# A change to a kernel

A Trainium2 kernel in raw Bass. Each change is traced through the code before it is run; then its result is given, and at the end why.

## The inputs

From the reference program:

~~~python
D_MODEL = 1024
BATCH = 1
SEQ = 256
DEPTH = 2
SC_GROUPS = 8
SC_WIDTH = 512
SC_WIDTH_CONV = 3
CF_GROUPS = 8
CF_WIDTH = 512
CF_WIDTH_CONV = 31
EV_IN = 3 * SC_WIDTH + 2 * CF_WIDTH
EV_OUT_IN = SC_WIDTH + CF_WIDTH
LRU_HEADS = 8
LRU_WIDTH = 512
LRU_BLOCK = LRU_WIDTH // LRU_HEADS
LRU_CONV = 4
LRU_C = 8.0
DIL_PATTERNS = ((128, 1), (512, 4), (2048, 16))
N_DIL_GROUPS = len(DIL_PATTERNS)
DIL_HEADS = 4
DIL_HEAD_DIM = 64
DIL_OUT = DIL_HEADS * DIL_HEAD_DIM
DIL_QKV = N_DIL_GROUPS * DIL_OUT
ATTN_BLOCK = 128
OD_IN = 2 * LRU_WIDTH + 3 * DIL_QKV
OD_OUT_IN = LRU_WIDTH + DIL_OUT
D_FF = 2816
FFN_CONV = 3
N_EVEN = (DEPTH + 1) // 2
N_ODD = DEPTH // 2
EPS = 1e-6
MIX_WIDTH = D_MODEL
POOL_WIDTH = MIX_WIDTH // 2
POOL_WINDOWS = (2, 4, 8, 16)
POOL_GROUPS = len(POOL_WINDOWS)
POOL_GC = POOL_WIDTH // POOL_GROUPS
N_HEADS = 4
QK_NOPE = 128
QK_ROPE = 64
V_HEAD = 128
QK_HEAD = QK_NOPE + QK_ROPE
MLA_WIDTH = N_HEADS * V_HEAD
Q_LORA = 384
KV_LORA = 256
Q_BLOCK = 128
def setup_inputs(seed=0):
    out = dict(first_inputs(seed))
    for name, value in second_inputs(seed + 1).items():
        if name != "x":
            out[name + "_2"] = value
    return out
def setup_inputs(seed=0):
    import zlib
    import numpy as np
    out = dict(_drawn_inputs(seed))
    spreads = {}
    factors = {'ev_cf_conv_b': 4.728,
     'ev_cf_ln_b': 8.0,
     'od_lru_conv_b': 3.863,
     'od_lru_ba': 32.679,
     'od_lru_bx': 8.0,
     'od_q_norm_g': 8.0,
     'od_k_norm_g': 8.0,
     'ffn_conv_b': 8.0,
     'ada_b_2': 6.86,
     'ffn1_norm_2': 8.0,
     'mix_norm_2': 6.043,
     'pool_scale_2': 6.293,
     'q_a_norm_2': 8.0,
     'kv_a_norm_2': 8.0,
     'ffn2_norm_2': 8.0}
    for name, (base, spread) in spreads.items():
        noise = np.random.default_rng([zlib.crc32(name.encode()), seed]).standard_normal(out[name].shape)
        drawn = base * np.exp(spread * noise) if base else spread * noise
        out[name] = __import__('jax').numpy.asarray(drawn.astype(out[name].dtype))
    for name, factor in factors.items():
        out[name] = (out[name] * factor).astype(out[name].dtype)
    return out
~~~

## The kernel

This version passes the check below. Parts that the changes do not touch are left out, as marked.

~~~python
from contextlib import ExitStack
import concourse.bass as bass
from concourse import mybir
F32 = mybir.dt.float32
F32R = mybir.dt.float32r
BF16 = mybir.dt.bfloat16
I32 = mybir.dt.int32
ALU = mybir.AluOpType
ACT = mybir.ActivationFunctionType
AX = mybir.AxisListType
P = 128
D = 1024
S = 256
KD = D // P
F = 2816
FB = 256
NFB = F // FB
EPS = 1e-6
RW = S + 2
# ... lines 20 to 64 left out
def place_params():
    cols, groups, used = {}, [[]], 0
# ... lines 67 to 75 left out
        cols[e[0]] = g * P + P - free[g]
# ... lines 77 to 133 left out
class Steps:
# ... lines 135 to 142 left out
    def link(self, ins):
        self.wait(self.mark(ins))
def stream():
    base, n = {}, 0
    for name, k in ([("ev_in", 10), ("ev_out", 4), ("ffn0", 33), ("od_in", 13), ("od_out", 4), ("ffn1", 33)]
                    + [(f"{s}{l}", k) for l in range(2) for s, k in
                       (("fa", 33), ("w_in", 5), ("q_b", 2), ("kv_b", 1), ("w_out", 4), ("fb", 33))]):
# ... lines 150 to 152 left out
U0, NUNITS = stream()
FFNS = ["ffn0", "ffn1", "fa0", "fb0", "fa1", "fb1"]
UNIT_SIZE = {}
for _l in range(2):
    UNIT_SIZE[U0[f"w_in{_l}"] + 2] = KD * 192
    UNIT_SIZE[U0[f"q_b{_l}"]] = UNIT_SIZE[U0[f"q_b{_l}"] + 1] = 3 * 384
for _i in range(4):
    UNIT_SIZE[U0["od_out"] + _i] = 6 * 256
QK_BANK = [4, 5, 6, 2, 7, 3]
EV_ORDER = [6, 8, 7, 9, 0, 1, 2, 3, 4, 5]
EV_BANK = {3: 0, 4: 1, 5: 6, 6: 4, 7: 5, 8: 2, 9: 3}
OD_ORDER = list(range(13))
W_ORDER = [2, 3, 4, 0, 1]
# ... lines 166 to 175 stand in the diff
ADA_FROM = dict(zip(ADA_GAP, ADA_SUMS))
ADA, ADA_AT, _a = {}, {}, 0
for (_ffn, _k), _name in zip(ADA_SUMS.items(), ADA_GAP):
    assert ADA_GAP[_name] == _k
    ADA_AT[_ffn] = ADA[_name] = _a
    _a += _k
assert _a == N_ADA
N_PAR = len(param_rows()) + 2
TWO_PI = 6.283185307179586
def two_pi_parts():
    import math
    parts, rest = [], TWO_PI
# ... lines 188 to 193 left out
def build(nc, A, const, out):
    ctx = ExitStack()
    with ctx:
        def sb(name, shape, dt=F32):
            return ctx.enter_context(nc.sbuf_tensor(name, shape, dt))
        def sem(name):
            return ctx.enter_context(nc.semaphore(name))
        raw = sb("raw", [P, RAW, UNIT])
        wh = sb("wh", [P, SPL, UNIT], F32R)
        wl = sb("wl", [P, SPL, UNIT], F32R)
        ada = sb("ada", [P, ADA_RING, D])
        X = sb("X", [P, KD, S])
        HP = sb("HP", [P, KD, 2, S], F32R)
        HH, HL = HP[:, :, 0, :], HP[:, :, 1, :]
        T = sb("T", [P, KD, S])
        Z = sb("Z", [P, 6720])
        WK = sb("WK", [P, 4608])
        FX = sb("FX", [P, KD * RW], F32R)
        XH = FX[:].rearrange("p (k s) -> p k s", s=RW)
        XL = sb("XL", [P, KD, S], F32R)
        FP = [FX[:, KD * RW - 1024:], FX[:, 0:1024]]
        FH = [f[:, 0:512].rearrange("p (k s) -> p k s", s=S) for f in FP]
        FL = [f[:, 512:1024].rearrange("p (k s) -> p k s", s=S) for f in FP]
# ... lines 217 to 223 stand in the diff
        CN = sb("CN", [P, NCONST])
        GM = sb("GM", [P, 6, KD])
        HG = sb("HG", [P, 4, KD])
        CA = sb("CA", [P, KD])
        SM = sb("SM", [P, 48])
        COS = sb("COS", [P, S])
        SIN = sb("SIN", [P, S])
        RT = sb("RT", [P, 512])
        RS = sb("RS", [P, 512])
        ZB = sb("ZB", [P, P], BF16)
        PW = sb("PW", [P, 4, P])
        PX = WK[:, 4096:4608].rearrange("p (t c) -> p t c", c=P)
        PS = ctx.enter_context(nc.psum_tensor("PS", [P, 8, 512], F32))
        def bank(i, a=0, n=512, rows=slice(0, P)):
            return PS[rows, i, a:a + n]
        def banks(i, n):
            return PS[:, i:i + n, :].rearrange("p b c -> p (b c)")
# ... lines 241 to 245 left out
        def cols(t, a, n, w=S):
            return t[:, a:a + n * w].rearrange("p (t s) -> p t s", s=w)
        def pairs(ap, w=S):
            return ap.rearrange("p (t s) -> p t s", s=w)
        def over(ap, n):
            return ap.unsqueeze(1).to_broadcast([ap.shape[0], n, ap.shape[1]])
# ... lines 252 to 260 left out
        w_used = sem("w_used")
# ... lines 262 to 271 left out
        t_ready = sem("t_ready")
        hh_ready, h_ready = sem("hh_ready"), sem("h_ready")
# ... lines 274 to 285 left out
        def ev(name):
            if name not in events:
                events[name] = sem("ev_" + name)
            return events[name]
        EV = {"U": 0, "V": 1144, "A": 2168, "B": 3192, "C": 4216, "P": 5240}
        OD = {"Q": 0, "K": 1536, "V": 3072, "X": 4608, "G": 5644}
        ML = {"C": 0, "KX": 1280, "QN": 1536, "QR": 2560, "KN": 3072, "KR": 4096, "V": 4352, "U": 5632}
# ... lines 293 to 461 left out
        def _(pe):
            mm = pe.matmul
            H, F = (HH, HL), (FH, FL)
            def raw_unit(n, dst, shift, first=None, between=None, narrow=P):
                w = weights(n, KD)
                rows = (P, narrow)
                width = RW if shift else S
                v = 4 * NORMS.index(first) if first else 0
                for m in range(2):
                    if m and first in ADA_GAP and first[0] == "f":
                        pe.wait_ge(ada_taken, list(ADA_GAP).index(first) + 1)
                    for k in range(KD):
                        if first and m == 0 and k % 2 == 0:
                            pe.wait_ge(hr_ready, v + k // 2 + 1)
                        for a in (0, 1):
                            mm(bank(dst + m, 0, width, slice(0, rows[m])), lhsT=w(a, k, m * P, rows[m]), rhs=XH[:, k, 0:width],
                               start=k == 0 and a == 0, stop=False, skip_group_check=True)
                if first:
                    between()
                for m in range(2):
                    for k in range(KD):
                        if first and m == 0 and k % 2 == 0:
                            pe.wait_ge(lr_ready, v + k // 2 + 1)
                        last = mm(bank(dst + m, 0, S, slice(0, rows[m])), lhsT=w(0, k, m * P, rows[m]), rhs=XL[:, k, :], start=False,
                                  stop=k == KD - 1, skip_group_check=True)
                last.then_inc(w_used, 1)
            def product(dst, lhs, rhs, k_tiles, first=True, fill=None):
# ... lines 489 to 491 left out
                for i, (k, a, b) in enumerate(order):
                    if fill and k % 2 == 0 and a == 0:
                        pe.wait_ge((hh_ready, h_ready)[b], FILL[fill] + k // 2 + 1)
# ... lines 495 to 497 left out
            def paired(bk, lhs, k_tiles, fill=None):
                if fill:
                    for k in range(k_tiles):
                        if k % 2 == 0:
                            pe.wait_ge(hh_ready, FILL[fill] + k // 2 + 1)
# ... lines 503 to 505 left out
                    for k in range(k_tiles):
                        if k % 2 == 0:
                            pe.wait_ge(h_ready, FILL[fill] + k // 2 + 1)
# ... lines 509 to 534 left out
            def ada_turn(name, bk):
                pe.wait_ge(ada_taken, list(ADA_GAP).index(name) + 1)
# ... lines 537 to 539 left out
            def norm(name):
                v = NORMS.index(name)
                for c in range(4):
                    pe.wait_ge(sq_sum, 4 * v + c + 1)
                    last = mm(bank(7, 0, S), lhsT=cn("ones"), rhs=cols(WK, 0, KD)[:, 2 * c, :],
                              start=c == 0, stop=c == 3)
                last.then_inc(stat, 1)
            def project(n, bk, k_tiles=KD, fill=None, token=False, narrow=P):
                w = weights(n, k_tiles)
                for m in range(2):
                    if token:
                        last = product(bank(bk, m * S, S), lambda p, k: H[p][:, k, m * P:(m + 1) * P],
                                       lambda p, k: w(p, k, 0, 256), k_tiles)
                    else:
                        c = narrow if m else P
                        last = product(bank(bk, m * S, S, slice(0, c)), lambda p, k: w(p, k, m * P, c),
                                       lambda p, k: H[p][:, k, :], k_tiles, fill=None if m else fill)
                last.then_inc(w_used, 1)
            def half_unit(n, bk, fill, second):
                w = weights(n, KD)
                for m in range(2):
                    for k in range(4 * second, 4 * second + 4):
                        if m == 0 and k % 2 == 0:
                            pe.wait_ge(h_ready, FILL[fill] + k // 2 + 1)
# ... lines 564 to 566 left out
                if second:
                    last.then_inc(w_used, 1)
            def ffn(f, name):
                n0, fb = U0[FFNS[f]], f * NFB
                shift = name not in ("ffn0", "ffn1")
                def wide(n, bk, off=0, fill=None):
# ... lines 573 to 575 left out
                    last.then_inc(w_used, 1)
                def down(n, par, j, off=0, ends=False, begins=False):
                    w = weights(n, 2, off)
                    pe.wait_ge(fl_ready, j + (fb + 2))
# ... lines 580 to 586 left out
                    last.then_inc(w_used, 1)
# ... lines 588 to 592 left out
                pe.wait_ge(root, NORMS.index(name) + 1)
                raw_unit(n0 + 1, 6, shift)
                pe.wait_ge(g_sum, fb + 1)
                raw_unit(n0 + 2, 4, shift)
                pe.wait_ge(u_sum, fb + 1)
                raw_unit(n0 + 3, 6, shift)
                down(n0 + 4, 0, 0, begins=True)
                def block(j, b, off=0):
                    pe.wait_ge(g_sum, j + fb)
# ... lines 602 to 604 left out
                    pe.wait_ge(u_sum, j + fb)
# ... lines 606 to 611 left out
                if name in ADA_GAP:
                    pe.wait_ge(g_sum, fb + NFB)
# ... lines 614 to 695 left out
            for second in (False, True):
                for u in range(3):
                    half_unit(U0["ev_out"] + u, u, "y_ev", second)
            project(U0["ev_out"] + 3, 3)
# ... lines 700 to 705 left out
            for u in range(3, 13):
                pe.wait_ge(z_out, 9 + {3: 1, 4: 1, 5: 3, 6: 3}.get(u, u - 3))
                project(U0["od_in"] + u, (u - 3) % 4, fill="mix1" if u == 3 else None, token=u >= 10)
# ... lines 709 to 723 left out
                if u == 11:
# ... lines 725 to 729 left out
                    for i, b in enumerate(QK_BANK):
                        mm(bank(b), lhsT=AR[0:12, i * P:(i + 1) * P], rhs=RS[0:12, :], start=True,
# ... lines 732 to 746 left out
            values(1)
            turn(2)
            spin(4, 6)
            values(2)
            for u in range(4):
                project(U0["od_out"] + u, u, k_tiles=6, fill="y_od" if u == 0 else None)
            ffn(1, "ffn1")
            for l in range(2):
                ffn(2 + 2 * l, f"fa{l}")
                n0 = U0[f"w_in{l}"]
                raw_unit(n0, 5, True, first=f"w{l}", between=lambda: norm(f"w{l}"))
# ... lines 758 to 766 stand in the diff
                            for t in range(k):
                                last = mm(bank(7, c, S), lhsT=cn("ones"), rhs=cols(WK, 0, 5)[:, a + t, :],
                                          start=t == 0, stop=t == k - 1)
                        last.then_inc(ev("mq_stat"), 1)
                ada_sum_rows(f"w{l}", 2)
                for i in range(2):
                    w = weights(U0[f"q_b{l}"] + i, 3)
                    if i == 0:
                        pe.wait_ge(h_ready, FILL[f"cqn{l}"] + 1)
                    hq = lambda p, k: H[p][:, k, :]
                    if i == 1:
                        pe.wait_ge(ada_taken, list(ADA_GAP).index(f"w{l}") + 1)
# ... lines 779 to 781 left out
                    last.then_inc(w_used, 1)
                w = weights(U0[f"kv_b{l}"], 2)
                pe.wait_ge(ev("pool_in"), 2 * l + 2)
# ... lines 785 to 792 left out
                last.then_inc(w_used, 1)
                pe.wait_ge(ev("q_out"), 3 * l + 3)
                pe.wait_ge(ada_out, ADA[f"w{l}"] + ADA_GAP[f"w{l}"])
                mm(bank(6), lhsT=cn("rot"), rhs=Z[:, ML["QR"]:ML["QR"] + 512], start=True, stop=True)
                mm(bank(0, 0, S), lhsT=cn("krdup", 64), rhs=Z[0:64, ML["KX"]:ML["KX"] + S], start=True, stop=True)
                mm(bank(0, S, S), lhsT=cn("krrot", 64), rhs=Z[0:64, ML["KX"]:ML["KX"] + S], start=True,
# ... lines 799 to 801 left out
                for g in range(4):
                    last = mm(bank(1 + g // 2, (g % 2) * S, S), lhsT=PW[:, g, :],
                              rhs=cols(WK, 2176, 4)[:, g, :], start=True, stop=True)
# ... lines 805 to 811 left out
                n0, fill = U0[f"w_out{l}"], f"yw{l}"
# ... lines 813 to 817 left out
                half_unit(n0, 4, fill, False)
                values(0)
                half_unit(n0 + 1, 5, fill, False)
                turn(1)
                spin(3, 7)
                values(1)
                half_unit(n0 + 2, 6, fill, False)
                for u in range(3):
                    half_unit(n0 + u, 4 + u, fill, True)
                project(n0 + 3, 7)
                ffn(3 + 2 * l, f"fb{l}")
            norm("final")
            for b in range(NB):
# ... lines 831 to 837 stand in the diff
        def _(act):
            A_ = act.activation
            act.dma_start(CN[:, 0:NFIRST], const[:, 0:NFIRST]).then_inc(const_in, 16)
            act.dma_start(AR[0:KD, 640:768], A["mix_norm_g"][0].rearrange("(t p) -> t p", p=P)).then_inc(mixn_in, 16)
            act.dma_start(RS[:, S:2 * S].bitcast(I32), A["positions_2"].to_broadcast([P, S])).then_inc(pos_in, 16)
            def hi(n, off=0):
                if n >= NUNITS:
                    return
                act.wait_ge(raw_in[n % RAW], 16 * (n // RAW + 1) + 16 * (6 // RAW) * off)
                if n >= SPL:
                    act.wait_ge(w_used, n - SPL + 1 + 6 * off)
                for dst, src in parts_of(n):
                    last = A_(dst(wh), src, ACT.Copy)
                last.then_inc(hi_done, 1)
            def raw(name, c, gain, shift=None, after=None):
                act.wait_ge(x_ready, 4 * NORMS.index(name) + c + 1)
                if after is not None and c == 2:
                    act.wait_ge(w_used, after)
                if gain is not None:
                    if shift is not None and c in (0, 2):
                        A_(XH[:, 2 * c:2 * c + 4, S:RW], SH[:, shift, 2 * c:2 * c + 4, :], ACT.Copy)
                    for t in (2 * c, 2 * c + 1):
                        last = A_(XH[:, t, 0:S], X[:, t, :], ACT.Copy, scale=gain(t))
                    last.then_inc(hr_ready, 1)
                for i in {0: (0,), 1: (1,), 2: (), 3: (2, 3)}[c]:
                    A_(cols(WK, 0, KD)[:, 2 * i:2 * i + 2, :], X[:, 2 * i:2 * i + 2, :], ACT.Square).then_inc(sq_ready, 1)
            def ada_take(name, bk):
                act.wait_ge(ada_rows, list(ADA_GAP).index(name) + 1)
                A_(AR[0:4, :].rearrange("p (h c) -> p h c", h=2), PS[0:4, bk:bk + 2, :], ACT.Copy).then_inc(ada_taken, 1)
            def norm(name, shift=None, deferred=None):
                v = NORMS.index(name)
                if deferred is not None:
# ... lines 870 to 875 stand in the diff
                        if shift is None:
                            A_(HH[:, 2 * c:2 * c + 2, :], T[:, 2 * c:2 * c + 2, :], ACT.Copy).then_inc(hh_ready, 1)
                        else:
                            for t in (2 * c, 2 * c + 1):
                                last = A_(HH[:, t, :], T[:, t, :], ACT.Identity, bias=MOD[:, shift + t:shift + t + 1])
                            last.then_inc(hh_ready, 1)
                return lambda: half(0), lambda: half(2)
            def fill(chunks, ready):
                for c in chunks:
                    ready(c)
                    A_(HH[:, 2 * c:2 * c + 2, :], T[:, 2 * c:2 * c + 2, :], ACT.Copy).then_inc(hh_ready, 1)
            def out_units(n0, name, gain, shift=None):
                for u in range(4):
                    if u < 3:
                        hi(n0 + u + 3)
                    raw(name, u, gain, shift)
            def ffn(f, chain):
                n0, fb, conv = U0[FFNS[f]], f * NFB, f < 2
                def part(j, par, ng, nu, nd, off=0, mid=None):
                    C = WK[:, par * 512:(par + 1) * 512]
                    G = WK[:, 1024 + par * 512:1536 + par * 512]
                    E = WK[:, 2048 + par * 512:2560 + par * 512]
                    act.wait_ge(w_used, ng + 1 + 6 * off)
                    if not (isinstance(j, int) and j == 0):
                        act.wait_ge(f_ready, j + fb)
                    start = isinstance(j, int) and j < 2
                    if not start:
                        A_(pairs(E), PS[:, 4:6, S:], ACT.Copy).then_inc(g_copy, 1)
                    if conv:
                        act.wait_ge(g_sum, j + (fb + 1))
                        for m in range(2):
                            c = PCOL[f"fcw{f}"] + 2 * 22 + m
                            b = PCOL[f"fcb{f}"] + m
                            last = A_(C[:, m * S:(m + 1) * S], E[:, m * S:(m + 1) * S], ACT.Identity,
                                      scale=PR[:, bass.ds(2 * j + c, 1)], bias=PR[:, bass.ds(2 * j + b, 1)])
                        last.then_inc(g_first, 1)
                    hi(ng + 3, off)
                    if conv:
                        act.wait_ge(g_tap, 4 * j + (4 * fb + 4))
                    else:
                        act.wait_ge(g_sum, j + (fb + 1))
                    if start and not conv:
                        for m in range(2):
                            last = A_(C[:, m * S:(m + 1) * S], C[:, m * S:(m + 1) * S], ACT.Silu,
                                      bias=BI[:, 4 * j + m:4 * j + m + 1])
# ... lines 921 to 923 left out
                    act.wait_ge(w_used, nu + 1 + 6 * off)
                    if not (isinstance(j, int) and j == 0):
                        act.wait_ge(fl_ready, j + fb)
                    if not start:
                        A_(pairs(G), PS[:, 6:8, S:], ACT.Copy).then_inc(u_copy, 1)
# ... lines 929 to 931 left out
                    act.wait_ge(f_ready, j + (fb + 2))
                    if isinstance(j, int) and j == 0:
                        A_(TF[0], pairs(G), ACT.Copy).then_inc(fh_ready, 1)
                    else:
                        A_(FP[par][:, 0:512], G, ACT.Copy).then_inc(fh_ready, 1)
# ... lines 937 to 947 left out
            def softmax(st, l, rounds):
# ... lines 949 to 958 left out
                def turned(r):
# ... lines 960 to 964 left out
                    A_(WK[:, rd["PT"]:rd["PT"] + n], banks(rd["pt"], rd["ns"])[:, 0:n],
                       ACT.Copy).then_inc(ev(st + "_turned"), 1)
# ... lines 967 to 974 left out
            first, second = norm("mix0")
            first()
            def diag(i):
# ... lines 978 to 980 left out
                A_(DG[:, i % DIAGS, :], cn("ident"), ACT.Copy, scale=pc("cfw", 4 * k + t)).then_inc(ev("cf_diag"), 1)
            n0 = U0["ev_in"]
            for u in range(8):
                act.wait_ge(w_used, n0 + u + 1)
# ... lines 985 to 997 left out
                elif u < 6:
                    A_(Z[:, EV["B"] + 512 * (u - 4):][:, 0:512], b, ACT.Copy).then_inc(z_out, 1)
                else:
                    A_(Z[:, EV["C"] + 512 * (u - 6):][:, 0:512], b, ACT.Copy).then_inc(z_out, 1)
# ... lines 1002 to 1025 left out
            A_(RT[:, 0:S], bank(7, 0, S), ACT.Sqrt, scale=1.0 / CF, bias=cn("eps")).then_inc(ev("ln_root"), 1)
# ... lines 1027 to 1029 left out
            for t in range(4):
                A_(T[:, 4 + t, :], cols(Z, EV["A"], 4)[:, t, :], ACT.Silu, scale=pc("lng", t),
                   bias=pc("lnb", t)).then_inc(ev("y_cf"), 1)
# ... lines 1033 to 1037 left out
            first, second = norm("mix1", deferred=U0["od_in"] + 2)
            n0 = U0["od_in"]
            def lru_tanh(t):
# ... lines 1041 to 1043 left out
                A_(WK[:, 1024 + t * S:1024 + (t + 1) * S], bank(b, S, S), ACT.Tanh, scale=0.5,
                   bias=SM[:, 4 + t:5 + t]).then_inc(ev("lru_tanh"), 1)
            def lru_decay(t):
                act.wait_ge(ev("lru_tanh"), t + 1)
                A_(T[:, 4 + t, :], T[:, 4 + t, :], ACT.Tanh, scale=SM[:, 8 + t:9 + t],
                   bias=SM[:, 8 + t:9 + t]).then_inc(ev("lru_decay"), 1)
            for u in range(13):
                act.wait_ge(w_used, n0 + u + 1)
# ... lines 1052 to 1061 left out
                elif u < 10:
# ... lines 1063 to 1065 left out
                    A_(Z[:, OD["Q"] + 512 * i:][:, 0:512], b, ACT.Copy).then_inc(ev("qk_out"), 1)
# ... lines 1067 to 1069 left out
                else:
                    A_(cols(Z, OD["V"], 2, QKV)[:, :, 256 * (u - 10):256 * (u - 9)], pairs(b),
                       ACT.Copy).then_inc(z_out, 1)
                if u == 10:
                    act.wait_ge(ev("qk_stat"), 6)
                    A_(RT[0:12, :], bank(7, rows=slice(0, 12)), ACT.Sqrt, bias=cn("eps", 12)).then_inc(ev("qk_root"), 1)
# ... lines 1076 to 1088 left out
            def taken(r):
# ... lines 1090 to 1093 left out
                A_(T[:, 4 + t:4 + t + n, rd["b"] * P:(rd["b"] + 1) * P],
                   PS[:, 7, t * P:(t + n) * P].rearrange("p (t s) -> p t s", s=P), ACT.Copy).then_inc(ev("dil_taken"), 1)
# ... lines 1096 to 1107 left out
                else:
                    act.wait_ge(ev("dil_taken"), 3)
            fill(range(3), ready)
            out_units(U0["od_out"], "ffn1", lambda t: pc("ffnn1", t))
            ffn(1, norm("ffn1", deferred=U0["ffn1"] + 2))
            for l in range(2):
                m0 = 72 * l
                gain = lambda i: lambda t: GM[:, 3 * l + i, t:t + 1]
                for c in range(4):
                    if c == 2:
                        ada_take(f"fa{l}", 5)
                    raw(f"fa{l}", c, gain(0), 3 * l, after=U0[("ffn1", "fb0")[l]] + 33)
# ... lines 1120 to 1130 stand in the diff
                            z = Z[:, ML["C"] + 512 * u + m * S:][:, 0:S]
                            last = A_(z, z, ACT.Identity, bias=BI[:, 2 * u + m:2 * u + m + 1])
# ... lines 1133 to 1139 stand in the diff
                        A_(z, z, ACT.Identity, bias=BI[:, 4:5]).then_inc(ev("mq_out"), 1)
                        act.wait_ge(ev("mq_out"), 3 * l + 3)
# ... lines 1142 to 1159 stand in the diff
                A_(Z[:, ML["QN"]:ML["QN"] + 512], bank(0), ACT.Copy).then_inc(ev("q_out"), 1)
                hi(nq + 3)
                act.wait_ge(w_used, nq + 2)
                A_(Z[:, ML["QN"] + 512:ML["QN"] + 1024], bank(2), ACT.Copy).then_inc(ev("q_out"), 1)
                A_(Z[:, ML["QR"]:ML["QR"] + 512], bank(1), ACT.Copy).then_inc(ev("q_out"), 1)
                hi(nq + 4)
                act.wait_ge(w_used, nq + 3)
                for b in range(NB):
                    A_(Z[:, ML["V"] + 512 * b:][:, 0:512], bank(5 + 2 * b), ACT.Copy).then_inc(ev("v_out"), 1)
                hi(nq + 5)
                rounds = latent_rounds()
                exps, turned = softmax("mla", l, rounds)
                def taken(r):
                    rd = rounds[r]
                    act.wait_ge(ev("mla_o"), 2 * l + r + 1)
                    A_(T[:, 4:8, r * P:(r + 1) * P], pairs(bank(rd["o"]), P), ACT.Copy).then_inc(ev("mla_taken"), 1)
# ... lines 1176 to 1180 left out
                fill((0, 1), ready)
# ... lines 1182 to 1187 left out
                fill((2, 3), ready)
                out_units(U0[f"w_out{l}"], f"fb{l}", gain(2), 3 * l + 2)
                ffn(3 + 2 * l, norm(f"fb{l}", shift=m0 + 48, deferred=U0[f"fb{l}"] + 2))
            for c in range(4):
                raw("final", c, None)
            norm("final")
            for b in range(NB):
                act.wait_ge(ev("out_turned"), 2 * b + 1)
                A_(Z[:, b * D:b * D + 512], bank(2 * b), ACT.Copy).then_inc(ev("o_sb"), 1)
                act.wait_ge(ev("out_turned"), 2 * b + 2)
                A_(Z[:, b * D + 512:(b + 1) * D], bank(2 * b + 1), ACT.Copy).then_inc(ev("o_sb"), 1)
        @block.vector
        def _(dve):
            own = Steps(dve, dv)
            tt, ts, stt = dve.tensor_tensor, dve.tensor_scalar, dve.scalar_tensor_tensor
            def lo(n, off=0):
                if n >= NUNITS:
                    return
                dve.wait_ge(hi_done, n + 1 + 6 * off)
                for dst, src in parts_of(n):
                    last = tt(dst(wl), src, dst(wh).bitcast(F32), ALU.subtract)
                last.then_inc(split_done, 1)
            def ada_read(name, bk=6):
                at, n = ADA[name], ADA_GAP[name]
                dve.wait_ge(ada_used, list(ADA_GAP).index(name) + 1)
                m = MOD[:, KD * at:KD * (at + n)].rearrange("p (v t) -> p v t", t=KD)
                tt(m, bank(bk, 0, 4 * KD).rearrange("p (t v) -> p v t", v=4)[:, 0:n, :], m, ALU.add).then_inc(ada_out, n)
            def raw_lo(name, c, gain):
                at = 4 * NORMS.index(name) + c + 1
                dve.wait_ge(hr_ready, at)
                dve.wait_ge(x_ready, at)
                for t in (2 * c, 2 * c + 1):
                    last = stt(XL[:, t, :], X[:, t, :], gain(t), XH[:, t, 0:S].bitcast(F32), ALU.mult, ALU.subtract)
                last.then_inc(lr_ready, 1)
            def norm(name, gain, shift=None, deferred=None, before=None):
                v = NORMS.index(name)
                if name != "final":
                    raw_lo(name, 3, gain)
                if before is not None:
                    lo(before)
                if deferred is not None:
# ... lines 1229 to 1234 stand in the diff
                        last = stt(T[:, t, :], X[:, t, :], gain(t), RS[:, 0:S], ALU.mult, ALU.mult)
# ... lines 1236 to 1242 stand in the diff
                    else:
                        for t in (2 * c, 2 * c + 1):
                            last = stt(HL[:, t, :], T[:, t, :], MOD[:, shift + t:shift + t + 1],
                                       HH[:, t, :].bitcast(F32), ALU.add, ALU.subtract)
                        last.then_inc(h_ready, 1)
                if name == "final":
                    for c in range(4):
                        chunk(c)
                    return
                def half(c):
                    chunk(c)
                    chunk(c + 1)
                    rest(c)
                    rest(c + 1)
                return lambda: half(0), lambda: half(2)
            def fill(name, chunks, ready):
                for c in chunks:
                    ready(c)
                    dve.wait_ge(hh_ready, FILL[name] + c + 1)
                    tt(HL[:, 2 * c:2 * c + 2, :], T[:, 2 * c:2 * c + 2, :], HH[:, 2 * c:2 * c + 2, :].bitcast(F32),
                       ALU.subtract).then_inc(h_ready, 1)
            def residual(i, gate, bk):
                if gate is None:
                    x = X[:, 2 * i:2 * i + 2, :]
                    tt(x, pairs(bank(bk)), x, ALU.add).then_inc(x_ready, 1)
                    return
                for t in (2 * i, 2 * i + 1):
                    last = stt(X[:, t, :], bank(bk, (t % 2) * S, S), gate(t), X[:, t, :], ALU.mult, ALU.add)
                last.then_inc(x_ready, 1)
            def out_units(n0, name, gain, gate=None, first=0):
                for u in range(4):
                    dve.wait_ge(w_used, n0 + u + 1)
                    residual(u, gate, first + u)
                    if 0 < u < 3:
                        raw_lo(name, u - 1, gain)
                    if u < 3:
                        lo(n0 + u + 3)
                    if u == 2:
                        raw_lo(name, 2, gain)
            def ada_step(at, at_z, off, k):
# ... lines 1283 to 1287 left out
                else:
                    dve.wait_ge(ada_sum, KD * off + step)
                    ins = stt(total, w, CA[:, k:k + 1], total, ALU.mult, ALU.add)
                ins.then_inc(ada_sum, 1)
            def ffn(f, name, gain, gate=None, chain=None, at_end=None):
                n0, fb, conv = U0[FFNS[f]], f * NFB, f < 2
                fc = f * (NFB - 2) - 1
                sums = ADA_SUMS.get(FFNS[f], 0)
                def part(j, par, ng, nu, nd, off=0, ks=(), mid=None):
# ... lines 1297 to 1300 left out
                    C = WK[:, par * 512:(par + 1) * 512]
# ... lines 1302 to 1304 left out
                    if start:
                        dve.wait_ge(w_used, ng + 1)
# ... lines 1307 to 1310 left out
                    else:
                        dve.wait_ge(g_copy, j + fc)
                        tt(pairs(E if conv else C), PS[:, 4:6, 0:S], pairs(E), ALU.add).then_inc(g_sum, 1)
                    if conv:
                        dve.wait_ge(g_first, j + (fb + 1))
                        for k in (1, 0):
                            d = 2 - k
                            for m in range(2):
                                w = PCOL[f"fcw{f}"] + k * 22 + m
                                if k == 0:
                                    dve.wait_ge(g_tap, 4 * j + (4 * fb + m + 1))
# ... lines 1322 to 1326 left out
                    if start:
                        dve.wait_ge(w_used, nu + 1)
# ... lines 1329 to 1332 left out
                    else:
                        dve.wait_ge(u_copy, j + fc)
                        tt(pairs(G), PS[:, 6:8, 0:S], pairs(G), ALU.add).then_inc(u_sum, 1)
                    dve.wait_ge(g_act, j + (fb + 1))
                    dve.wait_ge(u_sum, j + (fb + 1))
# ... lines 1338 to 1348 left out
                    dve.wait_ge(fh_ready, j + (fb + 1))
                    if isinstance(j, int) and j == 0:
                        tt(TF[1], pairs(G), TF[0].bitcast(F32), ALU.subtract).then_inc(fl_ready, 1)
# ... lines 1352 to 1368 left out
                for i in range(4):
                    if i < 3:
                        dve.wait_ge(acc, 3 * f + i + 1)
                    else:
                        dve.wait_ge(w_used, n0 + 33)
# ... lines 1374 to 1442 left out
            for i in range(4):
                dve.wait_ge(ev("x_turned"), i + 1)
                dve.tensor_copy(X[:, 2 * i:2 * i + 2, :], pairs(bank(i))).then_inc(x_ready, 1)
# ... lines 1446 to 1450 left out
            first, second = norm("mix0", mixn0, before=1, deferred=2)
# ... lines 1452 to 1462 left out
            U = cols(Z, EV["U"], 4, 30 + S)
            V = cols(Z, EV["V"], 4)
            own.mark(dve.memset(U[:, :, 0:30], 0.0))
            padded = own.mark(dve.memset(cols(Z, EV["P"], 4, 2 + S)[:, :, 0:2], 0.0))
            for u, dst in enumerate((Z[:, EV["A"]:EV["A"] + 512], WK[:, 0:512], Z[:, EV["A"] + 512:EV["A"] + 1024])):
                dve.wait_ge(w_used, n0 + u + 1)
                b = (0, 4, 2)[u]
                tt(pairs(dst), PS[:, b:b + 2, 0:S], over(RS[:, 0:S], 2), ALU.mult).then_inc(z_out, 1)
# ... lines 1471 to 1498 left out
            stt(e, lam, -1.0, lam, ALU.mult, ALU.max).then_inc(ev("lam_abs"), 1)
# ... lines 1500 to 1527 left out
            dve.wait_ge(w_used, n0 + 10)
# ... lines 1529 to 1534 left out
            C = cols(Z, EV["C"], 4)
# ... lines 1536 to 1544 left out
            for t in range(4):
                own.wait(marks[-4 + t])
                tt(T[:, t, :], C[:, t, :], cols(Z, EV["B"], 4)[:, t, :], ALU.mult).then_inc(ev("y_sc"), 1)
            dve.wait_ge(ev("cf_tap"), len(pe_taps))
            for i in range(2):
                v = V[:, 2 * i:2 * i + 2, :]
                tt(v, v, pairs(bank(4 + i)), ALU.add).then_inc(ev("cf_conv"), 1)
            dve.wait_ge(ev("ln_sum"), 1)
            Dv = cols(Z, EV["A"], 4)
            stt(Dv, over(bank(7, 0, S), 4), -1.0 / CF, V, ALU.mult, ALU.add).then_inc(ev("ln_diff"), 1)
# ... lines 1555 to 1563 left out
            tt(Dv, Dv, over(RS[:, 0:S], 4), ALU.mult).then_inc(ev("ln_normed"), 1)
# ... lines 1565 to 1570 left out
            first, second = norm("mix1", mixn1, deferred=U0["od_in"] + 2, before=U0["od_in"] + 1)
# ... lines 1572 to 1575 left out
            for u, dst in enumerate(dsts):
                dve.wait_ge(w_used, n0 + u + 1)
                b = (0, 4, 2)[u]
                tt(dst, PS[:, b:b + 2, 0:S], over(RS[:, 0:S], 2), ALU.mult).then_inc(z_out, 1)
# ... lines 1580 to 1611 left out
            lo(n0 + 9)
            own.mark(stt(TI, TI, 1.0, XC, ALU.add, ALU.mult))
            dve.wait_ge(ev("lru_sqrt"), 1)
            own.link(tt(SQ, SQ, Q, ALU.mult))
            lo(n0 + 10)
            own.mark(tt(TI, TI, SQ, ALU.mult))
            own.link(ts(TP, Q, 2.0, -1.0, ALU.mult, ALU.add))
            lo(n0 + 11)
# ... lines 1620 to 1622 left out
            lo(n0 + 12)
            dve.wait_ge(z_out, 13)
            own.wait(own.n)
            for t in range(4):
                tt(T[:, t, :], SQ[:, t * S:(t + 1) * S], cols(Z, OD["G"], 4)[:, t, :], ALU.mult).then_inc(ev("y_lru"), 1)
# ... lines 1628 to 1634 left out
            dve.reciprocal(RS[0:12, :], RT[0:12, :]).then_inc(ev("qk_r"), 1)
            lo(n0 + 13)
            for i, b in enumerate(QK_BANK):
                dve.wait_ge(ev("qk_wide"), i + 1)
                z = Z[:, OD["Q"] + 512 * i:][:, 0:512]
                stt(z, z, SM[:, 12:13] if i < 3 else pc("kng"), bank(b), ALU.mult, ALU.mult).then_inc(ev("qk_n"), 1)
            lo(n0 + 14)
# ... lines 1642 to 1644 left out
            lo(n0 + 15)
# ... lines 1646 to 1655 left out
            fill("y_od", range(3), ready)
            out_units(U0["od_out"], "ffn1", ffnn1)
            chain = norm("ffn1", ffnn1, deferred=U0["ffn1"] + 2)
            ffn(1, "fa0", lambda t: GM[:, 0, t:t + 1], chain=chain)
            for l in range(2):
                m0 = 72 * l
                gain = lambda i: lambda t: GM[:, 3 * l + i, t:t + 1]
                half = lambda i: lambda t: HG[:, 2 * l + i, t:t + 1]
                chain = norm(f"fa{l}", gain(0), shift=m0, deferred=U0[f"fa{l}"] + 2, before=U0[f"fa{l}"] + 1)
                def at_end():
                    ada_read(f"fa{l}", 4)
                    dve.wait_ge(ada_out, ADA[f"fa{l}"] + ADA_GAP[f"fa{l}"])
                    gain_cols(l, 1)
                    if l:
# ... lines 1670 to 1676 stand in the diff
                    b = (5, 0, 2)[u]
                    if u < 2:
                        tt(pairs(Z[:, ML["C"] + 512 * u:][:, 0:512]), PS[:, b:b + 2, 0:S], over(RS[:, 0:S], 2), ALU.mult)
                        dve.tensor_reduce(BI[:, 2 * u:2 * u + 2], PS[:, b:b + 2, S:RW], AX.X, ALU.add).then_inc(ev("mq_raw"), 1)
                    else:
                        tt(Z[:, ML["C"] + 1024:][:, 0:S], bank(2, 0, S), RS[:, 0:S], ALU.mult)
# ... lines 1683 to 1707 stand in the diff
                for g in range(4):
                    d = 2 ** g
                    a = 2 ** (g + 1) - 1
                    own.link(tt(dst[:, g:, a:], src[:, g:, a:], src[:, g:, a - d:16 + S - d], ALU.add))
                    src, dst, other = dst, other, dst
                for g in range(4):
                    W = (WA, WB)[g % 2]
                    own.mark(tt(W[:, g, 16:32], W[:, g, 16:32], cols(cn("edge"), 0, 4, 16)[:, g, :], ALU.mult))
                lo(n0 + 8)
                own.wait(own.n)
                for g in range(4):
                    W = (WA, WB)[g % 2]
                    stt(cols(WK, 2176, 4)[:, g, :], W[:, g, 16:], 1.0 / 2 ** (g + 1), UP[:, g, 16:],
                        ALU.mult, ALU.subtract).then_inc(ev("pool_diff"), 1)
                lo(n0 + 9)
# ... lines 1723 to 1729 left out
                QR, t2 = Z[:, ML["QR"]:ML["QR"] + 512], WK[:, 0:512]
                KR = Z[:, ML["KR"]:ML["KR"] + S]
# ... lines 1732 to 1734 left out
                own.mark(tt(pairs(t2), pairs(bank(6)), over(SIN[:], 2), ALU.mult))
                own.mark(tt(pairs(QR), pairs(QR), over(COS[:], 2), ALU.mult))
                own.mark(tt(WK[:, 512:768], bank(0, S, S), SIN[:], ALU.mult))
                own.link(tt(KR, bank(0, 0, S), COS[:], ALU.mult))
# ... lines 1739 to 1741 left out
                dve.tensor_copy(Z[:, ML["KN"]:ML["KN"] + 1024], banks(3, 2)).then_inc(ev("kn_out"), 1)
                lo(n0 + 10)
# ... lines 1744 to 1755 left out
                fill(f"yw{l}", (0, 1), ready)
# ... lines 1757 to 1759 left out
                fill(f"yw{l}", (2, 3), ready)
                out_units(U0[f"w_out{l}"], f"fb{l}", gain(2), lambda t: MOD[:, m0 + 40 + t:m0 + 41 + t], first=4)
                chain = norm(f"fb{l}", gain(2), shift=m0 + 48, deferred=U0[f"fb{l}"] + 2)
                if l == 0:
                    ffn(3, "fa1", lambda t: GM[:, 3, t:t + 1], half(1), chain)
                else:
                    ffn(5, "final", None, half(1), chain)
# ... lines 1767 to 1788 left out
~~~

## The check

Each version is built for the chip and then run in the instruction-level simulator with its race detector on. The run must end, and the outputs must be finite and agree with the reference within bounds. A version can fail by a data race, a semaphore race, a deadlock, NaN or inf, wrong values, a read of memory that it has not written, or a refusal by the build. The simulator fills memory that was never written with NaN and refuses most reads of bytes that still belong to an earlier tile. The race detector takes semaphore waits and drains, with what follows from them, as order. Queue order serves between TensorE's matmuls and transposes, except in the row-tile case below; on another engine it does not order a compute instruction's write after an earlier compute instruction's read, whatever the distance. It also counts as data races, when nothing orders them, two engines on one PSUM bank and 32-partition quadrant, reads included; two matmuls from different row tiles of one tiling mode into one bank and quadrant; and two Pool instructions in which different Q7 cores both read or both write the same 16 partitions, the cores being counted from each operand's start partition. A wait on an engine's compute instruction covers its earlier compute instructions. Most reads of SBUF or PSUM bytes last written under another tensor's name are refused, padding included.

## Change 1, to the kernel above

~~~diff
--- before.py
+++ after.py
@@ -166,10 +166,11 @@
 FILL, _n = {}, 0
 for _name, _k in ([("mix0", 4), ("y_ev", 4), ("ffn0", 4), ("mix1", 4), ("y_od", 3), ("ffn1", 4)]
                   + [(f"{_s}{_l}", _k) for _l in range(2) for _s, _k in
-                     (("fa", 4), ("w", 4), ("cqn", 1), ("yw", 4), ("fb", 4))]):
+                     (("fa", 4), ("cqn", 1), ("yw", 4), ("fb", 4))]):
     FILL[_name] = _n
     _n += _k
 NORMS = ["mix0", "ffn0", "mix1", "ffn1", "fa0", "w0", "fb0", "fa1", "w1", "fb1", "final"]
+WHOLE = [_n for _n in NORMS if _n not in ("w0", "w1")]
 ADA_SUMS = {"ffn0": 4, "ffn1": 3, "fa0": 4, "fb0": 3, "fa1": 4}
 ADA_GAP = {"od": 4, "fa0": 3, "w0": 4, "fa1": 3, "w1": 4}
 AC_AT = {"ffn0": 0, "ffn1": 0, "fa0": 1536, "fb0": 0, "fa1": 1536}
@@ -217,7 +218,7 @@
         TF = sb("FH0", [P, 2, S], F32R)[:], sb("FL0", [P, 2, S], F32R)[:]
         G0 = sb("G0", [P, KD])
         SH = sb("SH", [P, 6, KD, 2], F32R)
-        BI = sb("BI", [P, 8])
+        BI = sb("BI", [P, 10])
         AR = sb("AR", [P, D])
         PR = sb("PR", [P, (NPG - 1) * P + PG_ROWS[-1]])
         MOD = sb("MOD", [P, N_ADA * KD])
@@ -758,9 +759,8 @@
                 raw_unit(n0 + 1, 0, True)
                 raw_unit(n0 + 2, 2, True, narrow=64)
                 for u in range(3, 5):
-                    if u == 4:
-                        pe.wait_ge(ev("mq_raw"), 3 * l + 1)
-                    project(n0 + u, u + 1, fill=f"w{l}" if u == 3 else None)
+                    pe.wait_ge(ev("mq_raw"), 3 * l + u - 2)
+                    raw_unit(n0 + u, 4 * (4 - u), True)
                     if u == 3:
                         pe.wait_ge(ev("mq_sq"), 3 * l + 3)
                         for a, c, k in ((0, 0, 3), (3, S, 2)):
@@ -831,7 +831,7 @@
                 for h in range(2):
                     for t in range(4):
                         if b == 0:
-                            pe.wait_ge(t_ready, 4 * NORMS.index("final") + (4 * h + t) // 2 + 1)
+                            pe.wait_ge(t_ready, 4 * WHOLE.index("final") + (4 * h + t) // 2 + 1)
                         last = pe.transpose(bank(2 * b + h, t * P, P), T[:, 4 * h + t, b * P:(b + 1) * P], cn("ident"))
                     last.then_inc(ev("out_turned"), 1)
         @block.scalar
@@ -870,6 +870,9 @@
                     hi(deferred)
                 act.wait_ge(stat, v + 1)
                 A_(RT[:, 0:S], bank(7, 0, S), ACT.Sqrt, scale=1.0 / D, bias=cn("eps")).then_inc(root, 1)
+                if name not in WHOLE:
+                    return None
+                v = WHOLE.index(name)
                 def half(i):
                     for c in (i, i + 1):
                         act.wait_ge(t_ready, 4 * v + c + 1)
@@ -1120,11 +1123,13 @@
                 ffn(2 + 2 * l, norm(f"fa{l}", shift=m0, deferred=U0[f"fa{l}"] + 2))
                 for c in range(4):
                     raw(f"w{l}", c, gain(1), 3 * l + 1, after=U0[f"fa{l}"] + 33)
-                first, second = norm(f"w{l}", shift=m0 + 24, deferred=U0[f"w_in{l}"] + 2)
+                norm(f"w{l}", deferred=U0[f"w_in{l}"] + 2)
                 n0 = U0[f"w_in{l}"]
                 for u in range(5):
+                    if u == 4:
+                        act.wait_ge(ev("mq_normed"), 5 * l + 5)
+                        A_(HH[:, 0:5, :], pairs(Z[:, 0:1280]), ACT.Copy).then_inc(hh_ready, 1)
                     act.wait_ge(w_used, n0 + u + 1)
-                    b = bank(u + 1)
                     if u < 2:
                         act.wait_ge(ev("mq_raw"), 3 * l + u + 1)
                         for m in range(2):
@@ -1133,7 +1138,6 @@
                         last.then_inc(ev("mq_out"), 1)
                         act.wait_ge(ev("mq_out"), 3 * l + u + 1)
                         A_(WK[:, 512 * u:512 * (u + 1)], Z[:, ML["C"] + 512 * u:][:, 0:512], ACT.Square).then_inc(ev("mq_sq"), 1)
-                        (first, second)[u]()
                     elif u == 2:
                         act.wait_ge(ev("mq_raw"), 3 * l + 3)
                         z = Z[:, ML["C"] + 1024:][:, 0:S]
@@ -1142,18 +1146,18 @@
                         A_(WK[:, 1024:1280], z, ACT.Square).then_inc(ev("mq_sq"), 1)
                         z = Z[0:64, ML["KX"]:ML["KX"] + S]
                         A_(z, z, ACT.Identity, bias=BI[0:64, 5:6])
-                    else:
-                        A_(cols(Z, ML["U"], 4, 16 + S)[:, 2 * (u - 3):2 * (u - 2), 16:], pairs(b),
-                           ACT.Copy).then_inc(ev("pool_in"), 1)
-                    if u == 4:
-                        act.wait_ge(ev("mq_normed"), 5 * l + 5)
-                        A_(HH[:, 0:5, :], pairs(Z[:, 0:1280]), ACT.Copy).then_inc(hh_ready, 1)
                     hi(n0 + u + 3)
                     if u == 3:
                         act.wait_ge(ev("mq_stat"), l + 1)
                         A_(RT[:, 0:S], bank(7, 0, S), ACT.Sqrt, scale=1.0 / 384, bias=cn("eps"))
                         A_(RT[:, S:2 * S], bank(7, S, S), ACT.Sqrt, scale=1.0 / 256,
                            bias=cn("eps")).then_inc(ev("mq_root"), 1)
+                    if u >= 3:
+                        act.wait_ge(ev("pool_raw"), 2 * l + u - 2)
+                        for m in range(2 * (u - 3), 2 * (u - 2)):
+                            z = cols(Z, ML["U"], 4, 16 + S)[:, m, 16:]
+                            last = A_(z, z, ACT.Identity, bias=BI[:, 6 + m:7 + m])
+                        last.then_inc(ev("pool_in"), 1)
                 nq = U0[f"q_b{l}"]
                 ada_take(f"w{l}", 2)
                 act.wait_ge(w_used, nq + 1)
@@ -1229,6 +1233,9 @@
                     lo(deferred)
                 dve.wait_ge(root, v + 1)
                 own.link(dve.reciprocal(RS[:, 0:S], RT[:, 0:S]))
+                if name not in WHOLE:
+                    return None
+                nth = WHOLE.index(name)
                 def chunk(c):
                     dve.wait_ge(x_ready, 4 * v + c + 1)
                     for t in (2 * c, 2 * c + 1):
@@ -1236,7 +1243,7 @@
                     last.then_inc(t_ready, 1)
                 def rest(c):
                     dve.wait_ge(hh_ready, FILL[name] + c + 1)
-                    dve.wait_ge(t_ready, 4 * v + c + 1)
+                    dve.wait_ge(t_ready, 4 * nth + c + 1)
                     if shift is None:
                         tt(HL[:, 2 * c:2 * c + 2, :], T[:, 2 * c:2 * c + 2, :], HH[:, 2 * c:2 * c + 2, :].bitcast(F32),
                            ALU.subtract).then_inc(h_ready, 1)
@@ -1670,7 +1677,7 @@
                         half_cols(1, 0)
                     shift_cols(l, 2 - l)
                 ffn(2 + 2 * l, f"w{l}", gain(1), half(0), chain, at_end)
-                first, second = norm(f"w{l}", gain(1), shift=m0 + 24, deferred=U0[f"w_in{l}"] + 2, before=U0[f"w_in{l}"] + 1)
+                norm(f"w{l}", gain(1), deferred=U0[f"w_in{l}"] + 2, before=U0[f"w_in{l}"] + 1)
                 n0 = U0[f"w_in{l}"]
                 for u in range(3):
                     dve.wait_ge(w_used, n0 + u + 1)
@@ -1683,25 +1690,27 @@
                         tt(Z[0:64, ML["KX"]:ML["KX"] + S], PS[0:64, 3, 0:S], RS[0:64, 0:S], ALU.mult)
                         dve.tensor_reduce(BI[:, 4:5], bank(2, S, 2), AX.X, ALU.add)
                         dve.tensor_reduce(BI[0:64, 5:6], PS[0:64, 3, S:RW], AX.X, ALU.add).then_inc(ev("mq_raw"), 1)
-                    if u == 0:
-                        first()
-                        lo(n0 + 3)
-                    if u == 1:
-                        second()
+                    lo(n0 + u + 3)
                 UP = cols(Z, ML["U"], 4, 16 + S)
                 own.mark(dve.memset(UP[:, :, 0:16], 0.0))
-                for u in range(1, 4):
-                    lo(n0 + u + 3)
+                def pool_raw(u):
+                    dve.wait_ge(w_used, n0 + u + 1)
+                    b, m = 4 * (4 - u), 2 * (u - 3)
+                    tt(UP[:, m:m + 2, 16:], PS[:, b:b + 2, 0:S], over(RS[:, 0:S], 2), ALU.mult)
+                    dve.tensor_reduce(BI[:, 6 + m:8 + m], PS[:, b:b + 2, S:RW], AX.X, ALU.add).then_inc(ev("pool_raw"), 1)
+                pool_raw(3)
+                lo(n0 + 6)
                 dve.wait_ge(ev("mq_root"), l + 1)
-                own.link(dve.reciprocal(RS[:], RT[:]))
+                own.link(dve.reciprocal(RT[:], RT[:]))
                 ZC = cols(Z, ML["C"], 5)
                 for t in range(5):
                     c, g = (0, pc(f"qa{l}", t)) if t < 3 else (S, pc(f"kva{l}", t - 3))
-                    stt(ZC[:, t, :], ZC[:, t, :], g, RS[:, c:c + S], ALU.mult, ALU.mult).then_inc(ev("mq_normed"), 1)
+                    stt(ZC[:, t, :], ZC[:, t, :], g, RT[:, c:c + S], ALU.mult, ALU.mult).then_inc(ev("mq_normed"), 1)
                 dve.wait_ge(hh_ready, FILL[f"cqn{l}"] + 1)
                 dve.wait_ge(ev("mq_normed"), 5 * l + 5)
                 tt(HL[:, 0:5, :], pairs(Z[:, 0:1280]), HH[:, 0:5, :].bitcast(F32), ALU.subtract).then_inc(h_ready, 1)
                 lo(n0 + 7)
+                pool_raw(4)
                 dve.wait_ge(ev("pool_in"), 2 * l + 2)
                 WA, WB = cols(WK, 0, 4, 16 + S), cols(WK, 1088, 4, 16 + S)
                 src, dst, other = UP, WA, WB
~~~

### Trace

**Step 1. The diff, hunk by hunk.**
- `FILL` loses its `w` entries, so `hh_ready`/`h_ready` offsets shift. `WHOLE` is `NORMS` without `w0`, `w1`.
- `BI` grows from 8 to 10 columns.
- TensorE: units 3 and 4 of `w_in` change from `project` on H to `raw_unit(n0 + u, 4 * (4 - u), True)`. Unit 3 goes to banks 4,5 and unit 4 to banks 0,1, each after `mq_raw`.
- The final transposes index `t_ready` through `WHOLE`.
- ScalarE `norm` returns early for `w`. The HH copy moves before the `w_used` wait at u=4. Pool output becomes an in-place bias add on Z after `pool_raw`.
- VectorE `norm` returns early for `w`, and `rest` counts with `nth`.
- VectorE `lo` calls move. `pool_raw(3)` and `pool_raw(4)` are new. The second reciprocal writes RT in place instead of RS.

**Step 2. Counters.** `chunk` runs only for names in `WHOLE`, four `t_ready` increments each. Eight names precede `final` there, so its transposes wait for 33 to 36, and the ScalarE `half` uses the same index. `x_ready`, `stat` and `root` still count all of `NORMS`, and VectorE `chunk` keeps `4 * v` for `x_ready`. With the `w` fill gone on ScalarE, VectorE and TensorE alike, `FILL` matches the remaining increments: `cqn` gets one on each of `hh_ready` and `h_ready`. The counts are consistent.

**Step 3. Values of the pool path.** The old form used normalised H plus shift. The new form computes raw product times `RS[:, 0:S]`, plus the two shift columns S and S+1 summed into `BI[:, 6 + m:8 + m]`. For u=3, m=0 and columns 6,7 are used; for u=4, m=2 and columns 8,9, within the ten allocated. ScalarE reads `BI[:, 6 + m:7 + m]` for m=0,1 and then 2,3. The reduce over `PS[:, b:b + 2, S:RW]` yields two values per partition, which matches. RS must still hold the first norm's root when `pool_raw(4)` runs, and it does, because the second reciprocal now goes to RT. Every operand is at most one PSUM tensor with an SBUF one, which VectorE allows.

**Step 4. Deadlock at the new waits?** At l=0, TensorE unit 3 waits `mq_raw` ≥ 1 and unit 4 waits `mq_raw` ≥ 2; VectorE supplies 1, 2, 3 after units 0, 1, 2. Unit 3's square sums wait `mq_sq` ≥ 3, supplied by ScalarE at u=2. VectorE `pool_raw(3)` waits `w_used` n0+4, which ends unit 3. ScalarE at u=3 issues `hi(n0 + 6)` before blocking on `mq_stat`, so `lo(n0 + 6)` is served. At u=4 ScalarE needs `mq_normed` 5, then `w_used` n0+5, issues `hi(n0 + 7)`, and only then waits `pool_raw` 2. VectorE's `lo(n0 + 7)` precedes `pool_raw(4)` and needs only that `hi`. The printed chain advances.

**Step 5. PSUM reuse on entry to the new units.** Unit 3 writes banks 4,5. Bank 5 held half of unit 0 and is released by `mq_raw` 1, whose increment sits on the reduce after the multiply. Bank 4 was last read by `ada_read(f"fa{l}", 4)`, earlier on the VectorE queue than that increment; a wait on an engine's compute instruction covers its earlier compute instructions. Unit 4 writes banks 0,1, which held unit 1 and are released by `mq_raw` 2. Entry is ordered.

**Step 6. PSUM reuse after unit 4: who frees banks 0,1?** Formerly unit 4 was in bank 5, so `q_b` found bank 0 free since `mq_raw` 2. Now unit 4's result sits in banks 0,1 until VectorE runs `pool_raw(4)`: `tt(UP[:, m:m + 2, 16:], PS[:, b:b + 2, 0:S], ...)` with b=0. The next writer of bank 0 is `q_b` unit 0. ScalarE copies `bank(0)` into `QN` with the copy of banks 2 and 1 held back until `w_used` nq+2, so unit i=0 is the one that fills bank 0.

Its printed wait is `pe.wait_ge(h_ready, FILL[f"cqn{l}"] + 1)`. That is satisfied by `tt(HL[:, 0:5, :], ...).then_inc(h_ready, 1)`. On VectorE the order is: that `tt`, then `lo(n0 + 7)`, then `pool_raw(4)`. The increment therefore covers instructions before it, while the bank 0 read comes after it.

**Step 7. Could another wait close it?** Candidates:
- `weights(U0[f"q_b{l}"] + i, 3)` for i=0 concerns unit n0+5. VectorE split it with `lo(n0 + u + 3)` at u=2, well before `pool_raw(4)`. Its body is left out, but its unit is split too early to imply that read.
- `ada_taken` for `w` would imply it, since `ada_take` follows ScalarE's `pool_raw` wait, but that wait stands under `if i == 1`.
- `pool_in` ≥ 2l+2 is waited on only before `kv_b`, after both `q_b` units.
- `ada_sum_rows(f"w{l}", 2)` comes before; its body is left out. Its sums belong to the `fa{l}` feed-forward, per the `ADA_SUMS`/`ADA_GAP` pairing, and nothing printed ties it to `pool_raw`.
- `w_used` n0+5 orders unit 4's write before the read, not the read before `q_b`.

The three unchanged lines 779 to 781 are left out; they sit after the i==1 wait, and in the passing version no `pool_raw` semaphore existed for them to name.

**Step 8. The consequence.** For l=0: VectorE raises `h_ready` to its `cqn0` value. TensorE, finished with unit 4 and the ada rows, starts `q_b` unit 0 into bank 0. VectorE meanwhile splits unit n0+7 and then reads banks 0,1. TensorE write and VectorE read on one bank and quadrant are unordered. The Trainium skill's PSUM page says the hardware does not arbitrate such accesses but raises a collision error, so bank access must be guarded by semaphore. Data could also be overwritten: the pool channels would receive query products.

**Step 9. Remaining places, briefly.** Does ScalarE's earlier HH copy collide with readers of H? Units 3,4 no longer read H, and the preceding feed-forward's uses ended before unit 0's `w_used`. RT in place: ScalarE's `mq_root` precedes the reciprocal, and `own.link` orders it before its readers. UP columns 16 onward are written by VectorE, then ScalarE after `pool_raw`, then VectorE reads after `pool_in`; this chain is closed. XH and XL stay intact, as the next `raw` belongs to `fb` and follows `w_out`.

**Step 10. Weighing.** Counters, values and progress hold. The unordered pair on bank 0 exists on every schedule, since no printed wait separates `pool_raw(4)` from `q_b` unit 0. A detector working on semaphore order should report it on the first layer, ahead of any value comparison. The forecast is a data race.

Verdict before the run: it fails with a data race (chance of passing: 7 in 100).

### Result

The version failed with a data race.

~~~text
PsumBankConflict: PSUM bank conflict (core 0): DVE READ(PS) and the earlier PE WRITE(PS) both use PSUM bank 0, partitions 0-31, and nothing orders them: the earlier instruction is PE instruction #5877 and engine DVE is only synchronized with PE instructions through #5853.
Prior Instruction I-5331 :  PE Matmult out=[dt.float32@PS_set+256:[[4096, 128], [1, 256]]] in=[dt.float32r@HP_set+1024:[[4096, 128], [1, 256]], dt.float32r@wh_set+896:[[6144, 128], [1, 128]]] start_tensor_calc=False stop_tensor_calc=False tile_size=(128, 128) tile_position=(0, 0) 
Current Instruction I-11888 : DVE TensorTensor wait:S[w_used]>=135 out=[dt.float32@Z_set+6192:[[6720, 128], [272, 2], [1, 256]]] in=[dt.float32@PS_set:[[4096, 128], [512, 2], [1, 256]], dt.float32@RS_set:[[512, 128], [0, 2], [1, 256]]] op=AluOpType.mult 
~~~

## Trying a fix

Step 6 found this fault. The prior `PE Matmult` writes `PS_set+256` from `HP_set+1024`: `q_b` unit 0 at layer 0. The `DVE TensorTensor`, with `w_used` 135 and `Z_set+6192`, is `pool_raw(4)`. A wait on `pool_raw` at `2 * l + 2` before that unit is missing.

~~~diff
--- before.py
+++ after.py
@@ -774,4 +774,5 @@
                     if i == 0:
                         pe.wait_ge(h_ready, FILL[f"cqn{l}"] + 1)
+                        pe.wait_ge(ev("pool_raw"), 2 * l + 2)
                     hq = lambda p, k: H[p][:, k, :]
                     if i == 1:
~~~

Each layer raises `pool_raw` twice, so `2 * l + 2` is reached only after `pool_raw(4)` has read banks 0 and 1. The increment sits on the reduce and covers the multiply before it. No cycle shows: `pool_raw(4)` needs `w_used` 135 and `lo(n0 + 7)`, whose `hi` needs the same count, and none needs `q_b`. Banks 4 and 5 are covered by `pool_in` before `kv_b`. Left-out lines and value bounds remain the risk. Chance of passing: 88 in 100.

The patched version passed the check.

It was not run on a chip. The run bears out the cause: the added wait orders `q_b` unit 0 after the reads of `pool_raw(4)`. That unit can no longer start before `lo(n0 + 7)` and `pool_raw(4)` are done. Calling `pool_raw(4)` before the HL `tt` should also order the pair, since `h_ready` would then be raised after the reads; that was not run. ScalarE's printed wait at `u == 4` gives that `hi` "the same count"; that the wait inside `hi` asks for no more rests on the left-out `SPL`, and a value of 3 fits.

## Why change 1 failed

The check's text decides: two engines on one PSUM bank and quadrant need an order, and a wait on an engine's compute instruction covers its compute instructions up to the increment, not those after it. Before the change unit 4 sat in bank 5, and the last read of bank 0, that of unit 1, came before the `h_ready` increment on the VectorE queue.

A run on a chip could give wrong results, depending on timing: the Trainium skill's PSUM page says colliding reads return wrong data, and a `q_b` write that lands before the read replaces unit 4's values.

The trace in hindsight. The forecast was right. Steps 6 and 7 decided it, and step 8 placed the pair on layer 0, as the message shows. Step 7 rested partly on left-out lines: the bodies of `weights` and `ada_sum_rows`, and lines 779 to 781. The failing run settles that none of them orders the read before the write. The patched version's pass shows no second fault that the check finds. Step 3 says that `RS` holds the norm's root; it holds the reciprocal of the root, and the verdict did not turn on that.

To carry over. When a change moves a matmul result to another PSUM bank, find the next writer of that bank and check that some wait ahead of that write, directly or through another engine, follows from an increment on the last read of the old contents, or on a later compute instruction or drain on the reading engine's queue.
